# A change to a kernel

A Trainium2 kernel in Tile. Each change is traced through the code before it is run; then its result is given, and at the end why.

## The inputs

From the reference program:

~~~python
D_MODEL = 1024
BATCH = 1
SEQ = 2048
DEPTH = 1
DEC_BATCH = 8
DEC_SEQ = 8
PAST_LEN = 4096
PAGE_SIZE = 128
D_MIX = D_MODEL
HD_A = 64
H_A = (D_MIX // 2) // HD_A
D_A = H_A * HD_A
H_B = 4
DV_B = (D_MIX - D_A) // H_B
DK_B = DV_B // 2
D_B = H_B * DV_B
GATE_RANK = 16
GATE_TAU = 16.0
GLA_CHUNK = 64
DILATED = ((128, 1), (512, 4), (2048, 16))
MAX_WINDOW = 2048
BAND_BLOCK = 128
ROPE_THETA = 10000.0
EPS = 1e-6
SPLIT_SIZES = (D_A, D_A, D_A, H_B * DK_B, H_B * DK_B, D_B, GATE_RANK, D_A, D_B)
D_IN = sum(SPLIT_SIZES)
kernel_name = 'hymba_dilated_swa_gla_step'
_drawn_inputs = setup_inputs
def setup_inputs(seed: int = 0) -> dict:
    key = jax.random.key(seed)
    ks = jax.random.split(key, 13)
    win = min(MAX_WINDOW, PAST_LEN)
    nrm = lambda kk, shape, scale: scale * jax.random.normal(kk, shape, dtype=jnp.float32)
    return {
        'x_prompt': nrm(ks[0], (BATCH, SEQ, D_MODEL), 1.0),
        'x_sample': nrm(ks[1], (DEC_BATCH, DEC_SEQ, D_MODEL), 1.0),
        'cache_k_win': nrm(ks[2], (DEPTH, DEC_BATCH, win, H_A, HD_A), 1.0),
        'cache_v_win': nrm(ks[3], (DEPTH, DEC_BATCH, win, H_A, HD_A), 1.0),
        'state_gla': nrm(ks[4], (DEPTH, DEC_BATCH, H_B, DK_B, DV_B), 1.0),
        'norm_w': 1.0 + nrm(ks[5], (DEPTH, D_MODEL), 0.02),
        'w_in': nrm(ks[6], (DEPTH, D_MODEL, D_IN), D_MODEL ** -0.5),
        'w_gate_up': nrm(ks[7], (DEPTH, GATE_RANK, H_B * DK_B), GATE_RANK ** -0.5),
        'b_gate': nrm(ks[8], (DEPTH, H_B * DK_B), 0.1),
        'q_norm_w': 1.0 + nrm(ks[9], (DEPTH, HD_A), 0.02),
        'k_norm_w': 1.0 + nrm(ks[10], (DEPTH, HD_A), 0.02),
        'gla_norm_w': 1.0 + nrm(ks[11], (DEPTH, DV_B), 0.02),
        'w_out': nrm(ks[12], (DEPTH, D_MIX, D_MODEL), D_MIX ** -0.5),
    }
def setup_inputs(seed=0):
    import zlib
    import numpy as np
    out = dict(_drawn_inputs(seed))
    spreads = {}
    factors = {'q_norm_w': 62.511, 'gla_norm_w': 18.548}
    for name, (base, spread) in spreads.items():
        noise = np.random.default_rng([zlib.crc32(name.encode()), seed]).standard_normal(out[name].shape)
        drawn = base * np.exp(spread * noise) if base else spread * noise
        out[name] = __import__('jax').numpy.asarray(drawn.astype(out[name].dtype))
    for name, factor in factors.items():
        out[name] = (out[name] * factor).astype(out[name].dtype)
    return out
~~~

## The kernel

This version passes the check below. Parts that the changes do not touch are left out, as marked.

~~~python
from contextlib import ExitStack
import concourse.bass as bass
import concourse.tile as tile
from concourse import mybir
from concourse._compat import with_exitstack
F32 = mybir.dt.float32
F32R = mybir.dt.float32r
F16 = mybir.dt.float16
BF16 = mybir.dt.bfloat16
I32 = mybir.dt.int32
AF = mybir.ActivationFunctionType
ALU = mybir.AluOpType
AX = mybir.AxisListType
PSUM = bass.MemoryType.PSUM
DRAM = bass.MemoryType.DRAM
P = 128
# ... lines 17 to 22 left out
NS = 64
# ... lines 24 to 33 left out
BLOCKS = {
# ... lines 35 to 39 left out
    "vb": (2048, 512),
# ... lines 41 to 43 left out
def tile_hymba(ctx: ExitStack, tc: tile.TileContext, A: dict):
    nc = tc.nc
    PE, ACT, DVE, POOL, SP = nc.tensor, nc.scalar, nc.vector, nc.gpsimd, nc.sync
# ... lines 47 to 69 left out
    x_p = A["x_prompt"].rearrange("b s d -> (b s) d")
    x_s = A["x_sample"].rearrange("b s d -> (b s) d")
    w_in = A["w_in"][0]
    w_out = A["w_out"][0]
    y_p = A["y_prompt"].rearrange("b s d -> (b s) d")
    y_s = A["y_sample"].rearrange("b s d -> (b s) d")
    kw_p = A["k_win_prompt"].rearrange("l b s h d -> (l b s) (h d)")
    vw_p = A["v_win_prompt"].rearrange("l b s h d -> (l b s) (h d)")
    kn_s = A["k_new_sample"].rearrange("l b s h d -> (l b s) (h d)")
    vn_s = A["v_new_sample"].rearrange("l b s h d -> (l b s) (h d)")
# ... lines 80 to 84 left out
    ident = const("ident", [P, P], A["c_ident"])
    nw = const("nw", [P, KT], A["norm_w"][0].rearrange("(k p) -> p k", p=P))
# ... lines 87 to 95 left out
    def rsqrt(pool, out, ss, scale, n, w, tag, factor=1.0, eng=None):
# ... lines 97 to 99 left out
        (eng or DVE).tensor_scalar(v[:n], ss, scale, EPS, ALU.mult, ALU.add)
# ... lines 101 to 104 left out
        if w == 1:
            DVE.tensor_scalar(a[:n], r[:n], r[:n], half, ALU.mult, ALU.mult)
            DVE.tensor_scalar(a[:n], a[:n], v[:n], 1.5, ALU.mult, ALU.add)
            DVE.tensor_scalar(out, a[:n], r[:n], None, ALU.mult)
            return
        if eng is not None:
            eng.tensor_tensor(a[:n], r[:n], r[:n], ALU.mult)
            eng.tensor_tensor(a[:n], a[:n], v[:n], ALU.mult)
            eng.tensor_scalar(a[:n], a[:n], half, 1.5, ALU.mult, ALU.add)
# ... lines 114 to 117 left out
        DVE.scalar_tensor_tensor(out, a[:n], 1.5, r[:n], ALU.add, ALU.mult)
    class gla_core:
# ... lines 120 to 134 left out
        def turn(self):
# ... lines 136 to 138 left out
            POOL.tensor_tensor(prod[:C], zqk[:C, :, 0:256], zqk[:C, :, 256:512], ALU.mult)
            dd = gt.tile([P, nch * 4], F32, name=f"dd_{tagp}", tag="dd")
            DVE.tensor_reduce(
                dd[:C], prod[:C].rearrange("p c (h d) -> p (c h) d", d=64), AX.X, ALU.add
            )
            keep, two = self.keep
            Ac = self.Ac = keep.tile(
                [P, nch * 4, 64], F32, name=f"Ac_{tagp}", tag="A", bufs=two
            )
            POOL.tensor_tensor(
                Ac[:C],
                ident64[:C].unsqueeze(1).to_broadcast([C, nch * 4, 64]),
                dd[:C].unsqueeze(2).to_broadcast([C, nch * 4, 64]),
# ... lines 152 to 156 left out
            POOL.memset(gT[:], 1.0)
            pg = ps_p.tile([P, 512], F32, name=f"pg_{tagp}", tag="PT")
            for c in range(nch):
                PE.transpose(pg[:16, c * C : (c + 1) * C], zg[:C, c, :], ident[:C, :C])
            ACT.activation(gT[:16, :], pg[:16, :n], AF.Copy)
            for c in range(nch):
                pt = ps_p.tile([P, 512], F32, name=f"ptg_{tagp}_{c}", tag="PT")
                for i in range(4):
                    PE.transpose(
# ... lines 166 to 173 left out
        def decay(self):
# ... lines 175 to 177 left out
            for p in range(2):
                PE.matmul(
# ... lines 180 to 190 left out
            for p in range(2):
                DVE.tensor_tensor_scan(
                    b[:, p, :], self.scan_m[:, :n], la[:, p, :], 0.0, ALU.mult, ALU.add
# ... lines 194 to 196 left out
        def front(self, li):
# ... lines 198 to 203 left out
            dec = POOL.tensor_tensor(
                dv, bv, bv[:, :, 0:1, B - 1 : B].to_broadcast([P, M, 2, B]), ALU.subtract
# ... lines 206 to 208 left out
            for i, (rows, half) in enumerate(
                ((slice(0, P), 0), (slice(0, 64), 1), (slice(64, P), 1))
# ... lines 211 to 219 left out
            que = DVE.tensor_tensor(
                qbd[:, :, :n].rearrange("p i (m B) -> p i m B", B=B),
                qv[:, :, 1, :].unsqueeze(1).to_broadcast([P, 2, M, B]), ev[:, 1:3], ALU.mult,
            )
            st["pins"] = (dec.ins, que.ins)
        def back(self, li):
# ... lines 226 to 229 left out
            if B == 64:
                for c in range(nch):
                    for p in range(2):
                        PE.matmul(
# ... lines 234 to 242 left out
            for c in range(nch):
                for p in range(2):
                    o = (c * 2 + p) * 64
                    for k0 in range(0, C, 64):
                        PE.matmul(
# ... lines 248 to 252 left out
            DVE.copy_predicated(
                Ac[:C].rearrange("p g (m two B) -> p g m two B", two=2, B=B)[:, :, :, 1, :],
                self.mask[:C, li].bitcast(I32).unsqueeze(1)
                .to_broadcast([C, nch * 4, 32]).rearrange("p g (m B) -> p g m B", B=B),
                sc[:C, : nch * 128].rearrange("p (g m B) -> p g m B", g=nch * 4, B=B),
            )
        def queries(self):
            qe = self.qe = self.keep[0].tile(
                [P, 2, self.n], F32, name=f"qe_{self.tagp}", tag="qe", bufs=1
            )
            POOL.tensor_tensor(qe[:], self.qT, self.eb[:], ALU.mult)
# ... lines 264 to 268 left out
        def decayed(self, seg):
# ... lines 270 to 273 left out
            POOL.tensor_tensor(
                kd[:].rearrange("p a c -> p (a c)").rearrange("p (m s) -> p m s", s=seg),
                bv[:, :, seg - 1 : seg].to_broadcast([P, m, seg]), bv, ALU.subtract,
            )
            ACT.activation(kd[:], kd[:], AF.Exp, scale=1.0 / 16.0)
            POOL.tensor_tensor(kd[:], kd[:], self.kT, ALU.mult)
        def turned(self):
            gt, ps_t, C, nch, kd = self.keep[0], self.pools[2], self.C, self.nch, self.kd
            pt = ps_t.tile([P, 512], F32, name=f"ptk_{self.tagp}", tag="O")
            for c in range(nch):
                for p in range(2):
                    o = (c * 2 + p) * P
                    PE.transpose(pt[:C, o : o + P], kd[:, p, c * C : (c + 1) * C], ident[:])
            kdt = self.kdt = gt.tile([P, nch, 256], F32, name=f"kdt_{self.tagp}", tag="kdt", bufs=1)
            DVE.tensor_copy(kdt[:C].rearrange("p c f -> p (c f)"), pt[:C, : nch * 256])
    def gla_out(gt, O, n, row0, tagp, ss):
        ob = gt.tile([P, 512], F32, name=f"ob_{tagp}", tag="ob", bufs=2)
        ACT.activation(ob[:n], O[:n], AF.Copy)
# ... lines 292 to 315 left out
        while any(any(q is p for p in parts) for q in until):
# ... lines 317 to 324 left out
    ck, cv = (A[n_][0].rearrange("b w h d -> b w (h d)") for n_ in ("cache_k_win", "cache_v_win"))
    W = S
    with ExitStack() as c1:
        ps_Y, ps_S, ps_P, ps_O = (
            c1.enter_context(tc.tile_pool(name=f"ps_{n}", bufs=2, space=PSUM)) for n in "YSPO"
# ... lines 330 to 334 left out
        def right(stack, name, bufs):
            return stack.enter_context(
                tc.tile_pool(name=name, bufs=bufs, side="right", reuse_waits="tile")
# ... lines 338 to 357 left out
        def split(out, in_, f):
# ... lines 359 to 363 left out
            else:
                ACT.activation(f, in_, AF.Copy, scale=P_SCALE)
                ACT.activation(h, f, AF.Copy)
                POOL.tensor_tensor(l, f, h, ALU.subtract)
        def attend(tag, nh, nb, scores, mask, vf, nmf, denf, OT, pre=None, post=None, neg=-1.0):
            w = nb * P
            t = {}
            def qk():
                s_ps = ps_S.tile([P, 512], F32, name=f"s_{tag}", tag="S")
                s = t["s"] = sp.tile([P, 512], F32, name=f"p_{tag}", tag="s")
                for i in range(nh):
                    prods = scores(i)
                    for n, (q, k) in enumerate(prods):
                        PE.matmul(
# ... lines 378 to 382 left out
                for i in range(nh):
                    sl = slice(i * w, (i + 1) * w)
                    DVE.tensor_tensor_reduce(
                        s[:, sl], s_ps[:, sl], mask, neg, BIG, ALU.add, ALU.min, nmf(i)
# ... lines 387 to 390 left out
            def tr():
                p_ps = ps_P.tile([P, 512], F32, name=f"t_{tag}", tag="PT")
                for i in range(nh * nb):
                    PE.transpose(
# ... lines 395 to 399 left out
                w_ = slice(0, nh * w)
                split([pt[:, c, w_] for c in range(2)], p_ps[:, w_], t["s"][:, w_])
                yield
            def pv():
                for i in range(nh):
                    o_ = OT(i)
                    for n in range(2 * nb):
                        b, c = divmod(n, 2)
                        PE.matmul(
# ... lines 409 to 416 left out
        def added(out, O):
            o4 = O.rearrange("p (h c d) -> p h c d", c=2, d=HD)
# ... lines 419 to 421 left out
            DVE.tensor_tensor(out, o4[:, :, 0], l[:], ALU.add)
# ... lines 423 to 438 left out
        def prep(t):
# ... lines 440 to 472 left out
            for half in range(2):
                pt = ps_P.tile([P, 512], F32, name=f"ptx_{u}_{half}", tag="PT")
                for i in range(4):
                    k = 4 * half + i
                    PE.transpose(
# ... lines 478 to 494 left out
        def spread_max(v, tag):
            pt = ps_P.tile([P, 512], F32, name=f"mx_{tag}", tag="PT")
            PE.transpose(pt[:1, 0:P], v, ident[:])
            m = sm.tile([1, 1], F32, name=f"mm_{tag}", tag="mm")
            DVE.tensor_reduce(m[:], pt[:1, 0:P], AX.X, ALU.max)
            PE.matmul(
                pt[:, P : P + 1], ident[:1, :1].to_broadcast([1, P]), m[:], start=True, stop=True
# ... lines 502 to 573 left out
        def qk_take(nm_, i, g, z, inv, n, t, row0):
            if i == 0:
# ... lines 576 to 578 left out
                SP.dma_start(cs[:n], A["c_rope"][row0 : row0 + n])
                heads[t] = zs, ss, cs
            zs, ss, cs = heads[t]
            sq = zp.tile([P, 512], F32, name=f"sq_{nm_}_{t}", tag="z1")
            ACT.activation(sq[:n], z, AF.Square, scale=inv[:n])
            ACT.activation(zs[:n, i], z, AF.Copy, scale=inv[:n])
            DVE.tensor_reduce(
                ss[:n, i * NH : (i + 1) * NH], sq[:n].rearrange("p (h d) -> p h d", h=NH),
                AX.X, ALU.add,
            )
            return i == g - 1
        def qk_post(names, n, t):
# ... lines 591 to 594 left out
            rsqrt(sm, rs[:n, : g * NH], ss[:n, : g * NH], 1.0 / HD, n, g * NH, tag, eng=POOL)
            i0 = "qk".index(names[0])
            ct = sm.tile([P, 2, 2, 64], F32, name=f"ct_{tag}", tag="ct", bufs=1)
            POOL.tensor_tensor(
                ct[:n, :, :g], cs[:n].unsqueeze(2).to_broadcast([n, 2, g, 64]),
# ... lines 600 to 605 left out
            POOL.tensor_tensor(
                t1[:n, :g].rearrange("p g (h d) -> p g h d", h=NH),
                zs[:n, :g].rearrange("p g (h d) -> p g h d", h=NH),
                ct[:n, 0, :g].unsqueeze(2).to_broadcast([n, g, NH, 64]), ALU.mult,
            )
            for i in range(2):
                POOL.tensor_tensor(
                    t24[:, :, :, i, :], z4[:, :, :, 1 - i, :],
                    ct[:n, 1, :g, 32 * i : 32 * i + 32].unsqueeze(2).to_broadcast([n, g, NH, 32]),
                    ALU.mult,
                )
            DVE.tensor_tensor(t1[:n, :g], t1[:n, :g], t2[:n, :g], ALU.add)
            DVE.tensor_tensor(
                t2[:n, :g].rearrange("p g (h d) -> p (g h) d", h=NH),
                t1[:n, :g].rearrange("p g (h d) -> p (g h) d", h=NH),
                rs[:n, : g * NH].unsqueeze(2).to_broadcast([n, g * NH, 64]), ALU.mult,
# ... lines 622 to 624 left out
        def post(name, z, inv, n, t):
            done.add((name, t))
            row0 = S if t == "s" else t * P
            rows = slice(row0, row0 + n)
# ... lines 629 to 637 left out
            elif name == "g1":
# ... lines 639 to 645 left out
            elif name == "vb":
# ... lines 647 to 687 left out
        def sample_sum(acc, w, hs, c0, ncol):
            prods = [(part, k) for k in range(KT) for part in range(2)]
            for i, (part, k) in enumerate(prods):
                PE.matmul(
# ... lines 692 to 696 left out
            DVE.tensor_tensor(a[:, :ncol], a[:, :ncol], acc[:NS, :ncol], ALU.add)
# ... lines 698 to 714 left out
        def unit(m, pp, br, x):
            oc = slice(pp * 264, (pp + 1) * 264)
# ... lines 717 to 725 left out
            T = {}
# ... lines 727 to 748 left out
            def OT(i):
                if "O" not in T:
                    T["O"] = ps_O.tile([P, 512], F32, name=f"O_{br}_{m}_{pp}_{x}", tag="O")
                return T["O"][:, i * P : i * P + P]
            def post():
                added(T["o"][:, :, 0:64], T["O"][:])
# ... lines 755 to 757 left out
            for a in range(2):
                def scores(i, a=a):
                    k = kk[:, 4 * pp + 2 * a + i]
                    if br == 2:
                        k = k[:, x] if nb == 2 else k[:, x, m % 2]
                        qs = slice(x, 512, 4)
                    else:
# ... lines 765 to 767 left out
                        qs = slice(P * x, P * x + P)
# ... lines 769 to 786 left out
        def branch3(r):
            T = T3[r]
# ... lines 789 to 801 left out
            def OT(a, i):
                if ("O", a) not in T:
                    T["O", a] = ps_O.tile([P, 512], F32, name=f"O3_{r}_{a}", tag="O")
                return T["O", a][:, i * P : i * P + P]
            def post(a):
                o = T["o", a]
                added(o[:, :, 0:64], T["O", a][:])
# ... lines 809 to 829 left out
        def dot(out, kt, qt, tag):
            sk = sk_state["pool"]
            pr = sk.tile([P, 512], F32, name=f"pr_{tag}", tag="pr", bufs=1)
            POOL.tensor_tensor(pr[:], kt, qt, ALU.mult)
            sum_of(out, pr)
        def sum_of(out, pr):
            DVE.tensor_reduce(
                out, pr[:].rearrange("p (u k d) -> p u k d", u=2, k=4), AX.X, ALU.add
# ... lines 838 to 840 left out
        def sample_keys(b, t):
            sk = sk_state["pool"]
            qt = sk_state["q", t] = sk.tile([P, 512], F32, name=f"qb_{b}_{t}", tag="qbc")
            SP.dma_start(qt[:], q_s[8 * b + t : 8 * b + t + 1, :].to_broadcast([P, 512]))
# ... lines 845 to 871 left out
        for n_ in gmax:
            POOL.memset(gmax[n_][:], 0.28)
# ... lines 874 to 880 left out
        for k in range(4, KT):
            SP.dma_start(nwo[:, k : k + 1], A["gla_norm_w"][0].rearrange("(k p) -> p k", p=P))
        m3w = at1.tile([P, 384], F32, name="m3w")
        SP.dma_start(m3w[:], A["c_m3"])
        m3c = at1.tile([P, 384], F32, name="m3c")
        POOL.tensor_scalar(
# ... lines 887 to 894 left out
        for nm_, src in (("q", A["q_norm_w"]), ("k", A["k_norm_w"])):
            i = "qk".index(nm_)
            w = tabs[:, 0, i]
            SP.dma_start(w, src.to_broadcast([P, 64]))
            for half in range(2):
                SP.dma_start(
                    tabs[:, 1, i, 32 * half : 32 * half + 32],
                    src[:, 32 - 32 * half : 64 - 32 * half].to_broadcast([P, 32]),
# ... lines 903 to 946 left out
        def project(name, tiles):
            w, inv = loaded[name]
            _, ncol = BLOCKS[name]
            halves = [(name, 0, ncol)] if name != "g" else [("g0", 0, 272), ("g1", 272, 256)]
            for t in tiles:
# ... lines 952 to 954 left out
                for part, o0, nc_ in halves:
# ... lines 956 to 959 left out
                    else:
                        hi, lo = hT[t]
                        z = acc[:, :nc_]
                        cols = slice(o0, o0 + nc_)
                        for k in range(KT):
                            for i, (a_, p_) in enumerate(((hi, 0), (hi, 1), (lo, 0))):
                                PE.matmul(
# ... lines 967 to 1042 left out
        weave(host, att, [chain(load_w("g"), load_w("vb")), 4 * KT], [dots(), len(side) + 3])
# ... lines 1044 to 1047 left out
        gst, gl, gt, gc = (
            c_gla.enter_context(tc.tile_pool(name=n_, bufs=b_, reuse_waits="tile"))
            for n_, b_ in (("gst", 1), ("gl", 2), ("gt", 1), ("gc", 1))
        )
        gpools = (gl, gt, ps_O, ps_S, ps_P)
# ... lines 1053 to 1055 left out
        def gla_tables():
            SP.dma_start(wgu[:16, :], A["w_gate_up"][0])
            SP.dma_start(wgu[16:17, :], A["b_gate"])
            SP.dma_start(scan_m[:], A["c_scan"])
            for r0 in (0, 64):
                SP.dma_start(
                    masks[r0 : r0 + 64], A["c_gmask"][r0 : r0 + 64, :, r0 // 2 : r0 // 2 + 32]
# ... lines 1063 to 1065 left out
        for lst, nm_, shape, m, eng in (
            (st["E"], "E", [P, 3, 256], 2, DVE), (st["ks"], "ks", [P, 512], 3, DVE),
            (st["qbd"], "qbd", [P, 2, 256], 3, DVE), (Sbd, "Sbd", [P, 2, 256], 2, POOL),
# ... lines 1069 to 1074 left out
        POOL.memset(full[:], 0.0)
        mixed = set()
        ob_ss = kp.tile([P, 4 * (NT + 1)], F32, name="ob_ss")
        POOL.memset(ob_ss[:], 1.0)
# ... lines 1079 to 1081 left out
        def chunk(core, gc):
            c, r0 = gc % 2, gc * P
            ebv = core.eb[:].rearrange("p a (c s) -> p a c s", s=P)
            vb = vbs.pop(gc)
            old, new = Sbd[gc % 2], Sbd[(gc + 1) % 2]
            U = ps_O.tile([P, 512], F32, name=f"U_{gc}", tag="O")
            for h in range(4):
                p, j = divmod(h, 2)
                PE.matmul(
                    U[64 * j : 64 * j + 64, p * P : (p + 1) * P],
                    core.kdt[:, c, 64 * h : 64 * h + 64], vb[:, h * P : (h + 1) * P],
                    start=True, stop=True,
                )
            O = ps_O.tile([P, 512], F32, name=f"O_{gc}", tag="O")
            for p in range(2):
                if gc:
                    PE.matmul(
                        O[:, p * 256 : (p + 1) * 256], core.qe[:, p, c * P : (c + 1) * P],
                        old[:, p, :], start=True, stop=False,
                    )
                for j in range(2):
                    h = 2 * p + j
                    PE.matmul(
                        O[:, h * P : (h + 1) * P], full[:, c * 4 + h, :],
                        vb[:, h * P : (h + 1) * P], start=(gc == 0), stop=(gc == 0 or j == 1),
                    )
            for p in range(2):
                for j in range(2):
                    sl = slice(64 * j, 64 * j + 64)
                    DVE.scalar_tensor_tensor(
                        new[sl, p, j * P : (j + 1) * P], old[sl, p, j * P : (j + 1) * P],
                        ebv[sl, p, c, P - 1 : P],
                        U[sl, p * P : (p + 1) * P], ALU.mult, ALU.add,
                    )
            gla_out(gt, O, P, r0, f"c{gc}", at_heads(gc))
            mixed.add(gc)
        vbs = {}
        def fetch_vb(gc):
            vb = vbs[gc] = gl.tile([P, 512], F32, name=f"vb_{gc}", tag="vb")
            SP.dma_start(vb[:], vb_d[gc * P : (gc + 1) * P, :])
        def upto(name, t):
            while (name, t) not in done:
                yield WAIT
        def gla_prompt():
            NE, NL = S // 256, len(LEVELS)
            cores = [
                gla_core(gpools, st, 256 * e, 256, P, LEVELS, scan_m, masks, f"e{e}", full)
                for e in range(NE)
            ]
            cores[0].load()
            yield from upto("g0", 1)
            cores[0].load_gates()
            gla_tables()
            yield
            cores[0].turn()
            yield
            cores[0].decay()
            yield
            for e in range(NE + 1):
                core = cores[e] if e < NE else None
                last = cores[e - 1] if e else None
                nxt = cores[e + 1] if e + 1 < NE else None
                for s in range(NL + 2):
                    if core and s < NL:
                        core.front(s)
                    if last and s == 0:
                        last.turned()
                        for c in range(2):
                            yield from upto("vb", 2 * e - 2 + c)
                            fetch_vb(2 * e - 2 + c)
                    if core and s >= 2:
                        core.back(s - 2)
                    if last and s in (1, 2):
                        chunk(last, 2 * e - 3 + s)
                    if not core:
                        if s == 2:
                            return
                        yield
                        continue
                    if s == 3 and nxt:
                        yield from upto("g0", 2 * e + 3)
                        nxt.load()
                        nxt.load_gates()
                    if s == 5 and nxt:
                        nxt.turn()
                    if s == 6 and nxt:
                        nxt.decay()
                    if s == 7:
                        core.queries()
                        core.decayed(P)
                    if s == 8:
                        core.filled()
                    yield
        def sample_gla():
            while "dots" not in mixed:
                yield WAIT
            c_sg = ExitStack()
            g1 = c_sg.enter_context(tc.tile_pool(name="sg1", bufs=1, reuse_waits="tile"))
            scn = g1.tile([P, NS], F32, name="scan_s")
            SP.dma_start(scn[:], A["c_scan_s"])
            bm = g1.tile([NS, 8], F32, name="bm")
            SP.dma_start(bm[:], A["c_bm"])
            yield from upto("g0", "s")
            yield from upto("vb", "s")
            vb = g1.tile([NS, 512], F32, name="vb_s")
            SP.dma_start(vb[:], vb_d[S : S + NS, :])
            own = g1.tile([P, 512], F32, name="own", tag="vx")
            DVE.memset(own[:], 0.0)
            E, ks, qbd = (
                own[:, 0:192].rearrange("p (i c) -> p i c", i=3), own[:, 192:320],
                own[:, 320:448].rearrange("p (i c) -> p i c", i=2),
            )
            own = {"wgu": wgu, "E": [E] * 2, "ks": [ks] * 3, "qbd": [qbd] * 3}
            core = gla_core(
                gpools, own, S, NS, NS, LEVELS[:3], scn, masks, "smp", keep=(g1, 1)
# ... lines 1197 to 1202 stand in the diff
            yield
            for li in range(3):
                core.front(li)
                yield
                core.back(li)
            core.queries()
            core.decayed(8)
# ... lines 1210 to 1244 stand in the diff
                SP.dma_start(ob_d[S : S + NS, p * 256 : (p + 1) * 256], ob[:])
                for j in range(2):
                    h = 2 * p + j
                    jk = gt.tile([P, P], BF16, name=f"obq_s{h}", tag="obq", bufs=2)
                    ACT.activation(
                        jk[:NS], ob[:, j * P : (j + 1) * P], AF.Square,
# ... lines 1251 to 1262 stand in the diff
                            vb[:, h * P : (h + 1) * P].unsqueeze(1).to_broadcast([NS, 4, P]),
# ... lines 1264 to 1282 stand in the diff
        def late_dots():
            for _ in range(6):
                yield
            scs = []
            sk_state["pool"] = c_sk.enter_context(
                tc.tile_pool(name="sk3", bufs=2, reuse_waits="tile")
            )
            todo = [(b, t) for b in range(6, 8) for t in (0, 4, 1, 5, 2, 6, 3, 7)]
            prods, sums = [], []
            for i in range(len(todo) + 2):
                while "pins" not in st:
                    yield WAIT
                with ExitStack() as order:
                    for p_ in st["pins"]:
                        order.enter_context(tc.issue_after(p_))
                    for out, pr in sums:
                        sum_of(out, pr)
                    if i > 1 and todo[i - 2][1] == 7:
                        keep_scores(todo[i - 2][0], scs.pop(0))
                    if i < len(todo):
                        sample_keys(*todo[i])
                    sums = []
                    if 0 < i <= len(todo):
                        b, t = todo[i - 1]
                        if t == 0:
                            scs.append(sk_state["pool"].tile(
                                [P, 2, 64], F32, name=f"sck_{b}", tag="sc"
                            ))
                        out = scs[-1][:].rearrange("p g (u t k) -> p g t u k", u=2, t=8)[:, :, t]
                        for g, k_ in ((1, sk_state["k3", t]), (0, sk_state["k2", t % 4])):
                            pr = sk_state["pool"].tile(
                                [P, 512], F32, name=f"pr{g}_{b}_{t}", tag="pr", bufs=4
                            )
                            POOL.tensor_tensor(pr[:], k_[:], sk_state["q", t][:], ALU.mult)
                            sums.append((out[:, g], pr))
                yield
            c_sk.close()
            mixed.add("dots")
        def beginning():
            for _ in range(15):
                yield
        gla_all = [chain(beginning(), gla_prompt()), 74]
        late = [late_dots(), 25]
        host = [rest("g", "vb"), steps("g") + steps("vb")]
        fetch = [load_w("gb"), 2 * KT + 1]
        left = weave(host, gla_all, fetch, late, until=[host, fetch])
        late = [[late[0], 2] for g, n in left if g is late[0]]
        late.append([sample_gla(), 32])
        gla_all = [gla_all[0], 32]
        host = [rest("gb"), steps("gb")]
        fetch = [chain(load_w("o0"), load_w("o1")), 4 * KT + 2]
        left = weave(host, gla_all, fetch, *late, until=[gla_all, *late])
        assert len(left) == 2
        host, fetch = left
        fin = Sbd[NT % 2]
        for h in range(4):
            p, j = divmod(h, 2)
            SP.dma_start(
                A["state_gla_prompt"][0, 0, h], fin[64 * j : 64 * j + 64, p, j * P : (j + 1) * P]
            )
        c_gla.close()
        cb = c1.enter_context(tc.tile_pool(name="cb", bufs=2, reuse_waits="tile"))
        cb1 = c1.enter_context(tc.tile_pool(name="cb1", bufs=1, reuse_waits="tile"))
        place = lambda t: slice(0, 1) if t == "s" else slice(t + 1, t + 2)
        p2, smx, smxa = (cb1.tile([P, NT + 1], F32, name=n_) for n_ in ("p2", "smx", "smxa"))
        va = cb1.tile([P, 2], F32, name="va")
        for i, c_ in enumerate((2048.0 / M_SCALE, 1.0 / (P_SCALE * W_SCALE * H_SCALE * V_SCALE))):
            DVE.tensor_scalar(va[:, i : i + 1], powers["v"][:], c_, None, ALU.mult)
        ob_rs = cb1.tile([P, 4 * (NT + 1)], F32, name="ob_rs")
        rsqrt(cb1, ob_rs[:], ob_ss[:], 1.0 / 128.0, P, 4 * (NT + 1), "ob")
        def scales(c):
            DVE.tensor_scalar(p2[:, c], gmax["a"][:, c], va[:, 0:1], None, ALU.mult)
            DVE.tensor_scalar(
                p2[:, c], gmax["b"][:, c], 11.4 / M_SCALE, p2[:, c], ALU.mult, ALU.max
            )
            power(p2[:, c], p2[:, c])
            DVE.reciprocal(smx[:, c], p2[:, c])
            DVE.tensor_scalar(smxa[:, c], smx[:, c], va[:, 1:2], None, ALU.mult)
        def gates(t, n, rows):
            pool, tag = (cb1, "zs") if t == "s" else (cb, "z")
# ... lines 1363 to 1377 left out
        def normed(t, n, rows):
# ... lines 1379 to 1382 left out
            for h in range(4):
                s = slice(h * P, (h + 1) * P)
# ... lines 1385 to 1393 left out
        def turned(tag, mt):
            mhl = cb.tile([P, 2, KT, P], F16, name=f"mh_{tag}", tag="mh")
            for a in range(2):
                pt = ps_S.tile([P, KT, P], F16, name=f"tm_{tag}_{a}", tag="S")
                for k in range(KT):
                    PE.transpose(pt[:, k, :], mt[:, a, k * P : (k + 1) * P], ident16[:])
                ACT.activation(mhl[:, a], pt[:], AF.Copy)
            return mhl[:, 0], mhl[:, 1]
        def sample_parts(mix):
            n = NS
            mh = cb.tile([P, KT, P], F16, name="mh_s", tag="mh")
            for half in (1, 0):
                pt = ps_P.tile([P, 512], F32, name=f"mt_s_{half}", tag="PT")
                for i in range(4):
                    k = 4 * half + i
                    PE.transpose(
# ... lines 1410 to 1416 left out
        def finish(tag, n, mixed_parts, xsrc, ydst):
# ... lines 1418 to 1425 left out
            for nh in range(2):
                cs = slice(512 * nh, 512 * nh + 512)
# ... lines 1428 to 1436 left out
                for i, (k, a_, part) in enumerate(prods):
                    PE.matmul(
# ... lines 1439 to 1443 left out
                for r0 in range(0, P, n):
                    DVE.scalar_tensor_tensor(
                        x[:n, cs], Y[r0 : r0 + n], inv[:n], x[:n, cs], ALU.mult, ALU.add
# ... lines 1447 to 1449 left out
        def combine(t):
            rows = slice(t * P, (t + 1) * P)
# ... lines 1452 to 1463 left out
            DVE.tensor_tensor(
                w[:], nm, mn[:].unsqueeze(1).to_broadcast([P, 3, NH]), ALU.subtract
# ... lines 1466 to 1468 left out
            DVE.tensor_reduce(mn[:], dw[:].rearrange("p g h -> p h g"), AX.X, ALU.add)
            DVE.reciprocal(mn[:], mn[:])
            DVE.scalar_tensor_tensor(
                w[:], w[:], smxa[:, place(t)], mn[:].unsqueeze(1).to_broadcast([P, 3, NH]),
# ... lines 1473 to 1476 left out
            for g, eng in ((0, DVE), (1, POOL), (2, POOL)):
                t_ = cb1.tile([P, NH, HD], F32, name=f"tc_{t}_{g}", tag=f"t{g}")
                eng.tensor_tensor(
                    t_[:], oc[:, g, :, 0:64],
                    w[:, g].unsqueeze(2).to_broadcast([P, NH, HD]), ALU.mult,
                )
                ts_.append(t_)
            DVE.tensor_tensor(ts_[0][:], ts_[0][:], ts_[1][:], ALU.add)
            POOL.tensor_tensor(ts_[0][:], ts_[0][:], ts_[2][:], ALU.add)
# ... lines 1486 to 1511 left out
        def prompt_out():
            for t in range(NT):
                rows = slice(t * P, (t + 1) * P)
                if t == NT // 2:
                    at_s = slice(S, S + NS)
# ... lines 1517 to 1537 left out
        SP.dma_start(hm[:], A["c_hm"])
        P3x = ss1.tile([P, 4, 8, 36], F32, name="P3x")
        POOL.memset(P3x[:], 0.0)
        P2x = ss1.tile([P, 4, 4, 36], F32, name="P2x")
        POOL.memset(P2x[:], 0.0)
        qx = ss1.tile([P, 4, 8, 32], F32, name="qx")
        POOL.memset(qx[:], 0.0)
# ... lines 1545 to 1548 left out
        def sample_new():
            for nm_, src in (("q", q_d), ("k", k_d)):
# ... lines 1551 to 1553 left out
                for p in range(4):
                    PE.transpose(
# ... lines 1556 to 1561 left out
                else:
                    qv = qx[:].rearrange("p a b (t k) -> p a (b t) k", k=4)
                    for j in range(2):
                        js = slice(64 * j, 64 * j + 64)
                        for i in range(2):
                            DVE.tensor_copy(qv[js, i::2, :, 2 * i + j], ptv[js, i::2])
        def sample_pair(bp):
# ... lines 1569 to 1572 left out
            R = ps_O.tile([P, 512], F32, name=f"R_{bp}", tag="O")
            Scg = ss1.tile([P, 4, 2, 32], F32, name=f"Scg_{bp}", tag="Scg")
            POOL.tensor_copy(
# ... lines 1576 to 1578 left out
            for g in range(2):
                PE.transpose(
# ... lines 1581 to 1583 left out
            def scores(out, keys):
                for i in range(2):
                    for u, bb in QUADS:
                        PE.matmul(
# ... lines 1588 to 1594 left out
            for bb in range(2):
# ... lines 1596 to 1599 left out
                for p in range(4):
                    PE.transpose(
# ... lines 1602 to 1609 left out
            SP.dma_start(sm_[:], A["c_smask"][bp])
            mc = ss1.tile([P, 64], F32, name=f"mc_{bp}", tag="smc")
            SP.dma_start(mc[:], A["c_smult"][bp])
            pr = ss1.tile([P, 448], F32, name=f"spr_{bp}", tag="spr")
            sml = ss1.tile([P, 4], F32, name=f"sml_{bp}", tag="sml")
            DVE.tensor_tensor_reduce(
                pr[:], R[:, :448], sm_[:], -1.0, BIG, ALU.add, ALU.min, sml[:, 0:1]
# ... lines 1617 to 1622 left out
            DVE.tensor_tensor_reduce(
                pr[:, 384:], pr[:, 384:], mc[:], 1.0, 0.0, ALU.mult, ALU.add, sml[:, 2:3]
            )
            DVE.tensor_tensor(sml[:, 3:4], sml[:, 1:2], sml[:, 2:3], ALU.add)
            DVE.reciprocal(sml[:, 3:4], sml[:, 3:4])
            yield
            T = ps_P.tile([P, 512], F32, name=f"T_{bp}", tag="PT")
            for g in range(3):
                PE.transpose(T[:, g * P : (g + 1) * P], pr[:, g * P : (g + 1) * P], ident[:])
            PE.transpose(T[:NS, 384:512], pr[:, 384:448], ident[:])
# ... lines 1633 to 1647 left out
            OS = ps_O.tile([P, 512], F32, name=f"OS_{bp}", tag="O")
            def values(ps, vs_, i):
                for x, (u, bb) in enumerate(QUADS):
                    PE.matmul(
# ... lines 1652 to 1681 left out
            DVE.tensor_tensor(
                t_[:].rearrange("p (h d) -> p h d", h=4),
                OS[:, 0:256].rearrange("p (h d) -> p h d", h=4),
                hm[:].unsqueeze(2).to_broadcast([P, 4, HD]), ALU.mult,
            )
            oo = ss1.tile([P, HD], F32, name=f"soo_{bp}", tag="soo")
            DVE.tensor_reduce(oo[:], t_[:].rearrange("p (h d) -> p d h", h=4), AX.X, ALU.add)
# ... lines 1689 to 1695 left out
        def sample_attention():
# ... lines 1697 to 1699 left out
            mixed.add("attended")
        weave(out, [sample_attention(), 4 * 16])
_INS = [
    "x_prompt", "x_sample", "cache_k_win", "cache_v_win", "state_gla", "norm_w", "w_in",
# ... lines 1704 to 1741 left out
    row = np.arange(128)
# ... lines 1743 to 1753 left out
        same = (2 * bp + bb)[:, None] == kb[None, :]
# ... lines 1755 to 1783 left out
~~~

## The check

Each version is built for the chip and then run in the instruction-level simulator with its race detector on. The run must end, and the outputs must be finite and agree with the reference within bounds. A version can fail by a data race, a semaphore race, a deadlock, NaN or inf, wrong values, a read of memory that it has not written, or a refusal by the build. The simulator fills memory that was never written with NaN and refuses most reads of bytes that still belong to an earlier tile. Tile gives a tile its slot at its first write; tiles of one tag take their slots in the order in which the code first writes them, while other ready work may be reordered; a deadlock over slots is found when the kernel is built.

## Change 1, to the kernel above

~~~diff
--- before.py
+++ after.py
@@ -1197,6 +1197,13 @@
             )
             core.load()
             core.load_gates()
+            s0 = A["state_gla"][0]
+            S0 = [g1.tile([P, 8, P], F32, name=f"S0_{p}") for p in range(2)]
+            for h in range(4):
+                SP.dma_start(
+                    S0[h // 2][64 * (h % 2) : 64 * (h % 2) + 64],
+                    s0[:, h].rearrange("b k v -> k b v"),
+                )
             core.turn()
             yield
             core.decay()
@@ -1210,35 +1217,27 @@
             core.turned()
             yield
             qe, eb, kdt, Am = core.qe, core.eb, core.kdt, core.Ac
-            s0 = A["state_gla"][0]
             so = A["state_gla_sample"][0]
             ebv = eb[:].rearrange("p a (b t) -> p a b t", t=8)
             for p in range(2):
-                qxs = g1.tile([P, 8, 72], F32, name=f"qxs_{p}", tag="qxs")
-                POOL.memset(qxs[:], 0.0)
-                POOL.tensor_copy(
-                    qxs[:, :, 0:8], qe[:, p, :].rearrange("p (b t) -> p b t", t=8)
-                )
-                S0 = g1.tile([P, 8, 256], F32, name=f"S0_{p}", tag="S0")
-                POOL.memset(S0[:], 0.0)
+                O = ps_O.tile([P, 512], F32, name=f"O_s{p}", tag="O")
                 for j in range(2):
-                    SP.dma_start(
-                        S0[64 * j : 64 * j + 64, :, j * P : (j + 1) * P],
-                        s0[:, 2 * p + j].rearrange("b k v -> k b v"),
-                    )
-                yield
-                qxp = qxs[:].rearrange("p b s -> p (b s)")
-                O = ps_O.tile([P, 512], F32, name=f"O_s{p}", tag="O")
-                for bt in range(8):
-                    PE.matmul(
-                        O[:NS, 0:256], qxp[:, 64 * bt : 64 * bt + 64],
-                        S0[:, bt, :], start=(bt == 0), stop=False,
-                    )
-                for j in range(2):
-                    h = 2 * p + j
+                    h, js = 2 * p + j, slice(64 * j, 64 * j + 64)
+                    qxs = g1.tile([P, 8, 72], F32, name=f"qxs_{h}", tag="qxs")
+                    POOL.memset(qxs[:], 0.0)
+                    POOL.tensor_copy(
+                        qxs[js, :, 0:8], qe[js, p, :].rearrange("p (b t) -> p b t", t=8)
+                    )
+                    yield
+                    qxp = qxs[:].rearrange("p b s -> p (b s)")
+                    for bt in range(8):
+                        PE.matmul(
+                            O[:NS, j * P : (j + 1) * P], qxp[:, 64 * bt : 64 * bt + 64],
+                            S0[p][:, bt, :], start=(bt == 0), stop=False,
+                        )
                     PE.matmul(
                         O[:NS, j * P : (j + 1) * P], Am[:NS, h, :],
-                        vb[:, h * P : (h + 1) * P], start=False, stop=(j == 1),
+                        vb[:, h * P : (h + 1) * P], start=False, stop=True,
                     )
                 ob = g1.tile([NS, 256], F32, name=f"ob_s{p}", tag="ob")
                 ACT.activation(ob[:], O[:NS, 0:256], AF.Copy)
@@ -1251,12 +1250,12 @@
                         accum_out=at_heads("s")[:NS, h : h + 1],
                     )
                 yield
-                for j in range(2):
-                    h = 2 * p + j
-                    js = slice(64 * j, 64 * j + 64)
-                    sd = S0[js, :, j * P : (j + 1) * P]
-                    for q in range(2):
-                        sq = sd[:, 4 * q : 4 * q + 4, :]
+            for p in range(2):
+                for q in range(2):
+                    sq = S0[p][:, 4 * q : 4 * q + 4, :]
+                    U = ps_O.tile([P, 512], F32, name=f"U_s{p}{q}", tag="O")
+                    for j in range(2):
+                        h = 2 * p + j
                         vx = g1.tile([NS, 4, P], F32, name=f"vx_{h}_{q}", tag="vx")
                         POOL.tensor_tensor(
                             vx[:],
@@ -1264,19 +1263,26 @@
                             bm[:, 4 * q : 4 * q + 4].unsqueeze(2).to_broadcast([NS, 4, P]),
                             ALU.mult,
                         )
-                        POOL.tensor_tensor(
-                            sq, sq,
-                            ebv[js, p, 4 * q : 4 * q + 4, 7:8].to_broadcast([64, 4, P]), ALU.mult
+                        PE.matmul(
+                            U[64 * j : 64 * j + 64], kdt[:NS, 0, 64 * h : 64 * h + 64], vx[:],
+                            start=True, stop=True,
                         )
-                        U = ps_O.tile([P, 512], F32, name=f"U_s{h}{q}", tag="O")
-                        PE.matmul(
-                            U[js], kdt[:NS, 0, 64 * h : 64 * h + 64], vx[:], start=True, stop=True
-                        )
-                        DVE.tensor_tensor(
-                            sq, sq, U[js].rearrange("p (b v) -> p b v", b=4), ALU.add
-                        )
-                        yield
-                    SP.dma_start(so[:, h].rearrange("b k v -> k b v"), sd)
+                        if j == 0:
+                            POOL.tensor_tensor(
+                                sq, sq,
+                                ebv[:, p, 4 * q : 4 * q + 4, 7:8].to_broadcast([P, 4, P]),
+                                ALU.mult,
+                            )
+                            yield
+                    DVE.tensor_tensor(
+                        sq, sq, U[:].rearrange("p (b v) -> p b v", b=4), ALU.add
+                    )
+                    yield
+                for j in range(2):
+                    SP.dma_start(
+                        so[:, 2 * p + j].rearrange("b k v -> k b v"),
+                        S0[p][64 * j : 64 * j + 64],
+                    )
             c_sg.close()
             yield
         c_sk = ExitStack()
~~~

### Trace

1. The diff, hunk by hunk.
 - Hunk 1: two tiles `S0_0`, `S0_1` of [P, 8, P] F32 in pool `g1` (bufs=1), filled by four SP DMAs before `core.turn()`.
 - Hunk 2: the old `S0` of [P, 8, 256], its memset and its loads go. `qxs` is now made per head (tag "qxs", four tiles). `O` (ps_O, tag "O") gets one accumulation group per 128-column half, with a yield before each group.
 - Hunk 3: the state update becomes its own `for p` loop with q outside j. `U` is one tile per (p, q), shared by two heads.
 - Hunk 4: j=0 and j=1 matmuls go to the two partition halves of `U`. One Pool multiply and one DVE add cover 128 partitions. The output DMAs read `S0[p][64 * j : 64 * j + 64]`.

2. Do the two `S0` tiles share one slot? They carry `name=f"S0_{p}"` and no tag, in a pool of bufs=1. If the tag came from the variable, S0_1 could not be written until S0_0 was finished, yet S0_1's loads precede the reads of S0_0 in code order, so the question matters. The printed `p2, smx, smxa = (cb1.tile([P, NT + 1], F32, name=n_) for n_ in ...)` is also one call site in a bufs=1 pool. `scales(c)` writes `p2[:, c]`, `smx[:, c]` and `smxa[:, c]` for one c after another, so all three live together. That works only if the name makes the tag. Two slots therefore exist.

3. Space in `g1`. The old S0 took 8·256·4 = 8192 bytes per partition. The new pair takes 2·8·128·4 = 8192. `qxs` stays at 8·72·4 = 2304 and `vx` at 2048. There is no growth.

4. Is every byte of `S0` written now that the memset is gone?
 - h=0 writes S0[0][0:64], h=1 S0[0][64:128], h=2 S0[1][0:64], h=3 S0[1][64:128].
 - Each source `s0[:, h].rearrange("b k v -> k b v")` is [64, 8, 128], the full row of the destination.
 - All 128 partitions × 1024 elements are loaded, so no NaN fill remains. The DMA partition is dim 0 on the SBUF side, as it should be.

5. Does the output product stay right without the block-diagonal S0?
 - For h=1: p=0, js = 64..127. `POOL.memset(qxs[:], 0.0)` clears all rows and the copy fills `qxs[js, :, 0:8]` from `qe[js, p, :]`, which is [64, 8, 8] after the rearrange. Both operands start at partition 64.
 - The matmul contracts all 128 partitions, but rows 0..63 of the stationary operand are zero, and S0 is finite there, so only head 1's keys count.
 - Window bt=0: columns 0..63 hold b=0 at 0..7. Window bt=3: 192..255 holds b=3 at 216..223, output rows 24..31; b=2 ends at 151 and b=4 starts at 288, both outside. Window bt=7: 448..511 holds b=7 at 504..511, rows 56..63.
 - Each sample's queries meet its own state. In the old layout head h used rows 64j and columns jP, so the result is the same.

6. Accumulation bits on `O`. j=0: bt=0 has start=True on columns 0..127, bt=1..7 add, and the Am·vb matmul adds with stop. j=1: bt=0 has start=True on columns 128..255 of the same bank and quadrants 0-1. By the Trainium skill's PSUM page, this clears the whole bank's bits on those quadrants but no data. Is anything still to be added to columns 0..127? No: the Am matmul of j=0 precedes j=1's first matmul in the code, both on PE, both touch this bank, and the skill states that matmuls complete in program order. Columns 0..127 keep their sums. `ACT.activation(ob[:], O[:NS, 0:256], AF.Copy)` reads only written columns.

7. Slots of "qxs" (one). The memset for h=1 must wait for the nine matmuls of h=0, of which eight read qxs_0. Those wait on S0, qxs_0, Am and vb, all produced earlier, and on a slot for `O`. h=3 is the same chain. No cycle.

8. `O_s{p}` is now held across a yield, and `U_s{p}{q}` too. Tag "O" has two slots, and a prompt chunk may put `ptk`, `U_gc` and `O_gc` in between. Can that lock?
 - While O_s0 holds a slot, what remains for it is qxs_1's memset and copy, nine matmuls and the ACT copy into `ob_s0`. None first-writes a tile of tag "O".
 - For O_s1 the copy needs ob_s0's slot. That needs its DMA and the two Square activations into `obq_s0` and `obq_s1`, all traced before O_s1's first write.
 - A chunk's `obq` tiles traced in the gap come after those in tag order.
 - For U_s00 what remains is vx_1_0, the Pool multiply, one matmul and the DVE add. vx_1_0's slot waits only for the j=0 matmul.
 - So a blocked U_gc or O_gc waits for work that does not wait for it, and that ready work may go ahead. `U_gc` itself is freed by the DVE update, which does not read `O_gc`. The suspicion closes.

9. Update matmuls. j=0 writes U[0:64], j=1 writes U[64:128], each `start=True, stop=True` with 512 fp32 columns, exactly one bank. The second start clears quadrants 2-3 only, and nothing accumulates in 0-1. `kdt[:NS, 0, 64 * h : 64 * h + 64]` is [64, 64] and `vx` is [64, 4, 128], both starting at partition 0. All 128 rows of U are written before the add. The tag "vx" slot is also that of `own`, whose last use in the printed code is in `core.front` / `core.back`, ahead of this.

10. The Pool multiply: `sq` is [128, 4, 128] of S0[p]. `ebv[:, p, 4 * q : 4 * q + 4, 7:8]` is [128, 4, 1] broadcast to [P, 4, P]. Everything is in SBUF, so legal for Pool. It happens once per (p, q), at j == 0: q=0 takes b=0..3, q=1 takes b=4..7, for p=0 and p=1. Row 64j+k of eb belongs to head 2p+j, as the old `ebv[js, p, ...]` had it. The multiply overwrites S0[p] after the O matmuls that read it; these are accesses to a tracked tile, so Tile orders them.

11. The DVE add takes one PSUM input, `U[:].rearrange("p (b v) -> p b v", b=4)`, one SBUF input and an fp32 SBUF output, all starting at partition 0. It follows both the multiply (same tile) and both matmuls (same U). No engine touches U's bank while PE writes, since Tile orders by bank.

12. Output: `so[:, 2 * p + j]` as [64, 8, 128] from S0[p][64j:64j+64], after q=0 and q=1. Heads 0..3 are each written once, and `c_sg.close()` follows. `qe`, `kdt` and `Ac` come from `keep`, which is g1, so they live to this point. The line that allocates `eb` is left out; its last read is still at the end of the update, as before.

13. Early loads: the SP DMAs into fresh g1 slots may have to wait for tiles of the closed `sk3` pool. sample_gla starts only after `mixed.add("dots")`, so those tiles' accesses are all traced already and depend on nothing in sample_gla.

14. Weighing. No fault came out of the places traced. The riskiest new access is the second `start=True` in O's bank beside a finished half, closed by the j=0 group ending before j=1 starts. After it comes the tag "O" slot held across yields, closed by step 8. Values should match the old arithmetic apart from fp32 rounding. The forecast is that the version passes.

Verdict before the run: it passes the check (chance of passing: 90 in 100).

### Result

The version passed the check. It also gave the right result on a Trainium2 chip.

## Why change 1 passed

A near version failed with a data race:

~~~text
PsumBankConflict: PSUM bank conflict (core 0): PE WRITE(O_s0_13133) and the earlier PE WRITE(O_s0_13133) both use PSUM bank 6, partitions 0-31, and nothing orders them: the earlier instruction is PE instruction #11016 and engine PE is only synchronized with PE instructions through #11001. PSUM collision: two Tensor Engine matmuls from different row tiles (stationary operands at SBUF partitions 0 and 64, tiling mode 64x64) write the same PSUM bank quadrant (partitions 0-63 and 0-63) without ordering. The PE array runs different row tiles of one tiling mode concurrently; on trn2 this is NRT error 1004 (PSUM_COLLISION) at 4 or more fp32 columns per matmul and silently wrong sums at 1-2 columns. [cut]
~~~

From that version to this one:

~~~diff
--- before.py
+++ after.py
@@ -1221,18 +1221,18 @@
             ebv = eb[:].rearrange("p a (b t) -> p a b t", t=8)
             for p in range(2):
-                qxs = g1.tile([P, 8, 72], F32, name=f"qxs_{p}", tag="qxs")
-                POOL.memset(qxs[:], 0.0)
-                POOL.tensor_copy(
-                    qxs[:, :, 0:8], qe[:, p, :].rearrange("p (b t) -> p b t", t=8)
-                )
-                yield
-                qxp = qxs[:].rearrange("p b s -> p (b s)")
                 O = ps_O.tile([P, 512], F32, name=f"O_s{p}", tag="O")
                 for j in range(2):
                     h, js = 2 * p + j, slice(64 * j, 64 * j + 64)
+                    qxs = g1.tile([P, 8, 72], F32, name=f"qxs_{h}", tag="qxs")
+                    POOL.memset(qxs[:], 0.0)
+                    POOL.tensor_copy(
+                        qxs[js, :, 0:8], qe[js, p, :].rearrange("p (b t) -> p b t", t=8)
+                    )
+                    yield
+                    qxp = qxs[:].rearrange("p b s -> p (b s)")
                     for bt in range(8):
                         PE.matmul(
-                            O[:NS, j * P : (j + 1) * P], qxp[js, 64 * bt : 64 * bt + 64],
-                            S0[p][js, bt, :], start=(bt == 0), stop=False,
+                            O[:NS, j * P : (j + 1) * P], qxp[:, 64 * bt : 64 * bt + 64],
+                            S0[p][:, bt, :], start=(bt == 0), stop=False,
                         )
                     PE.matmul(
~~~

The place that could most easily have broken is the pair of per-head groups on `O`. Both write PSUM partitions 0-63 of one bank, while head data lies at SBUF partitions 0-63 (j=0) and 64-127 (j=1).

The near version took `qxp[js, ...]` and `S0[p][js, bt, :]`. Its stationary operands then started at partition 0 or 64, in 64x64 tiling mode. The message names these two row tiles writing one bank quadrant, both under `O_s0`, with nothing ordering them. The deciding rule is in the message and on the Trainium skill's PSUM page: different row tiles must not write one bank × quadrant at once, and queue order does not prevent it.

This version uses `qxp[:, 64 * bt : 64 * bt + 64]` and `S0[p][:, bt, :]`, so each product spans all 128 rows. The `Am[:NS, h, :]` product starts at partition 0 too, so no matmul into `O` starts at row 64. `POOL.memset(qxs[:], 0.0)` with the copy into `qxs[js, :, 0:8]` makes the other head's rows add zero. The kernel before the change also used all rows, with a block-diagonal `S0`.

The two `U` matmuls read from partition 0 and write different column tiles on disjoint partitions, which the PSUM page allows.

The trace in hindsight. The forecast was right, but the real risk was never named. Step 5 noted that the matmul "contracts all 128 partitions" and used it for values alone.

Step 6 rested the order on "matmuls complete in program order". That is true of the sums, but it does not rule out a collision: on the PSUM page, writes from different row tiles of one tiling mode into one bank × quadrant collide all the same. The fact that closes this is that every operand starts at partition 0. Step 14 accordingly ranked the cleared bits as the riskiest access.

Step 7 is false in "must wait for the nine matmuls of h=0": eight read `qxs_0`; the ninth reads `Am` and `vb`.

Step 2 inferred tagging from another call site, steps 9 and 12 leaned on left-out lines, and steps 8 and 13 reasoned about slots without a full trace. The simulator pass settles the slots, the build and the values there.

To carry over. When a matmul is split per head, check the SBUF start partition of each stationary operand against the PSUM bank and quadrants it writes: operands starting at 0 and 64 in one tiling mode must not share a bank quadrant unordered, and zero-padding to all 128 rows keeps them in one row tile.
